# A change to a kernel

A Trainium2 kernel in Tile. Each change is traced through the code before it is run; then its result is given, and at the end why.

## The reference

~~~python
import jax, jax.numpy as jnp
from jax import lax
import numpy as np
D_MODEL = 2048
BATCH = 1
SEQ = 512
DEPTH = 2
DEC_BATCH = 8
DEC_SEQ = 1
PAST_LEN = 4096
PAGE_SIZE = 128
D_MIX = D_MODEL
CONV_WIDTH = D_MIX // 2
RET_WIDTH = D_MIX - CONV_WIDTH
CONV_K = 3
RET_HEADS = 4
RET_HEAD_DIM = RET_WIDTH // RET_HEADS
RET_CHUNK = 128
ROPE_BASE = 10000.0
PLE_DIM = 256
NORM_EPS = 1e-6
GN_EPS = 1e-6
IN_COLS = 4 * CONV_WIDTH + 4 * RET_WIDTH
kernel_name = "hybrid_conv_retention_decoder_step"
def rmsnorm(x, g):
    xf = x.astype(jnp.float32)
    y = xf * lax.rsqrt(jnp.mean(xf * xf, axis=-1, keepdims=True) + NORM_EPS)
    return (y * g.astype(jnp.float32)).astype(x.dtype)
def rope(x, pos):
    half = x.shape[-1] // 2
    inv = jnp.power(ROPE_BASE, -jnp.arange(half, dtype=jnp.float32) / half)
    ang = pos.astype(jnp.float32)[:, None] * inv[None, :]
    cos = jnp.cos(ang)[None, :, None, :]
    sin = jnp.sin(ang)[None, :, None, :]
    xf = x.astype(jnp.float32)
    x1, x2 = xf[..., :half], xf[..., half:]
    return jnp.concatenate([x1 * cos - x2 * sin, x1 * sin + x2 * cos], axis=-1)
def retention_log_gamma():
    return jnp.log1p(-jnp.exp2(-5.0 - jnp.arange(RET_HEADS, dtype=jnp.float32)))
def retention_chunk(S, q, k, v, log_gamma):
    L = q.shape[1]
    idx = jnp.arange(L, dtype=jnp.float32)
    diff = idx[:, None] - idx[None, :]
    decay = jnp.where(diff >= 0.0,
                      jnp.exp(log_gamma[:, None, None] * jnp.maximum(diff, 0.0)[None]),
                      0.0)
    scores = jnp.einsum('blhd,bmhd->bhlm', q, k) * decay[None]
    intra = jnp.einsum('bhlm,bmhe->blhe', scores, v)
    q_dec = jnp.exp(log_gamma[None, :] * (idx[:, None] + 1.0))
    inter = jnp.einsum('blhd,bhde->blhe', q, S) * q_dec[None, :, :, None]
    k_dec = jnp.exp(log_gamma[None, :] * (L - 1.0 - idx[:, None]))
    S_new = (jnp.exp(log_gamma * L)[None, :, None, None] * S
             + jnp.einsum('blhd,blhe->bhde', k * k_dec[None, :, :, None], v))
    return S_new, intra + inter
def retention(q, k, v, S0, log_gamma):
    B, L, H, Dk = q.shape
    C = RET_CHUNK if L % RET_CHUNK == 0 else L
    n = L // C
    def to_chunks(t):
        return t.reshape(B, n, C, H, t.shape[-1]).transpose(1, 0, 2, 3, 4)
    def step(S, qkv):
        qc, kc, vc = qkv
        return retention_chunk(S, qc, kc, vc, log_gamma)
    S_final, o = lax.scan(step, S0, (to_chunks(q), to_chunks(k), to_chunks(v)))
    o = o.transpose(1, 0, 2, 3, 4).reshape(B, L, H, v.shape[-1])
    return o, S_final
def short_conv(u, buf, w):
    L = u.shape[1]
    ext = jnp.concatenate([buf.astype(u.dtype), u], axis=1)
    y = w[0] * ext[:, 0:L]
    for j in range(1, CONV_K):
        y = y + w[j] * ext[:, j:j + L]
    return y, ext[:, -(CONV_K - 1):]
def split_projection(z):
    widths = [CONV_WIDTH] * 4 + [RET_WIDTH] * 4
    points = [int(s) for s in np.cumsum(widths)[:-1]]
    return jnp.split(z, points, axis=-1)
def trunk_layer(x, p_i, pos, conv_buf, ret_S, norm_g, w_in, conv_w, gn_g, w_out, w_pg, w_ple):
    Bsz, L, _ = x.shape
    h = rmsnorm(x, norm_g)
    z = h @ w_in
    b_c, c_c, x_c, g_c, q, k, v, g_r = split_projection(z)
    conv_y, new_buf = short_conv(c_c * x_c, conv_buf, conv_w)
    y_conv = b_c * conv_y * jax.nn.silu(g_c)
    q = rope(q.reshape(Bsz, L, RET_HEADS, RET_HEAD_DIM), pos)
    k = rope(k.reshape(Bsz, L, RET_HEADS, RET_HEAD_DIM), pos) * (RET_HEAD_DIM ** -0.5)
    v = v.reshape(Bsz, L, RET_HEADS, RET_HEAD_DIM).astype(jnp.float32)
    o, new_S = retention(q, k, v, ret_S.astype(jnp.float32), retention_log_gamma())
    mu = jnp.mean(o, axis=-1, keepdims=True)
    var = jnp.mean(jnp.square(o - mu), axis=-1, keepdims=True)
    o = ((o - mu) * lax.rsqrt(var + GN_EPS)).reshape(Bsz, L, RET_WIDTH)
    y_ret = (o * gn_g.astype(jnp.float32)).astype(x.dtype) * jax.nn.silu(g_r)
    x = x + jnp.concatenate([y_conv, y_ret], axis=-1) @ w_out
    x = x + jax.nn.sigmoid(x @ w_pg) * (p_i @ w_ple)
    return x, new_buf, new_S.astype(x.dtype)
def setup_inputs(seed: int = 0) -> dict:
    key = jax.random.key(seed)
    ks = jax.random.split(key, 16)
    f32 = jnp.float32
    return {
        "x_prompt": jax.random.normal(ks[0], (BATCH, SEQ, D_MODEL), f32),
        "x_sample": jax.random.normal(ks[1], (DEC_BATCH, DEC_SEQ, D_MODEL), f32),
        "state_conv": jax.random.normal(ks[2], (DEPTH, DEC_BATCH, CONV_K - 1, CONV_WIDTH), f32),
        "state_ret": 0.5 * jax.random.normal(ks[3], (DEPTH, DEC_BATCH, RET_HEADS, RET_HEAD_DIM, RET_HEAD_DIM), f32),
        "p_prompt": jax.random.normal(ks[4], (DEPTH, BATCH, SEQ, PLE_DIM), f32),
        "p_sample": jax.random.normal(ks[5], (DEPTH, DEC_BATCH, DEC_SEQ, PLE_DIM), f32),
        "norm_g": 1.0 + 0.02 * jax.random.normal(ks[6], (DEPTH, D_MODEL), f32),
        "w_in": jax.random.normal(ks[7], (DEPTH, D_MODEL, IN_COLS), f32) * D_MODEL ** -0.5,
        "conv_w": jax.random.normal(ks[8], (DEPTH, CONV_K, CONV_WIDTH), f32) * CONV_K ** -0.5,
        "gn_g": 1.0 + 0.02 * jax.random.normal(ks[9], (DEPTH, RET_WIDTH), f32),
        "w_out": jax.random.normal(ks[10], (DEPTH, D_MIX, D_MODEL), f32) * D_MIX ** -0.5,
        "w_pg": jax.random.normal(ks[11], (DEPTH, D_MODEL, D_MODEL), f32) * D_MODEL ** -0.5,
        "w_ple": jax.random.normal(ks[12], (DEPTH, PLE_DIM, D_MODEL), f32) * PLE_DIM ** -0.5,
        "final_g": 1.0 + 0.02 * jax.random.normal(ks[13], (D_MODEL,), f32),
    }
def reference(x_prompt, x_sample, state_conv, state_ret, p_prompt, p_sample,
              norm_g, w_in, conv_w, gn_g, w_out, w_pg, w_ple, final_g):
    pos_prompt = jnp.arange(SEQ, dtype=jnp.int32)
    pos_sample = PAST_LEN + jnp.arange(DEC_SEQ, dtype=jnp.int32)
    hp, hs = x_prompt, x_sample
    conv_p, ret_p, conv_s, ret_s = [], [], [], []
    for i in range(DEPTH):
        buf0 = jnp.zeros((BATCH, CONV_K - 1, CONV_WIDTH), x_prompt.dtype)
        S0 = jnp.zeros((BATCH, RET_HEADS, RET_HEAD_DIM, RET_HEAD_DIM), jnp.float32)
        hp, nb, nS = trunk_layer(hp, p_prompt[i], pos_prompt, buf0, S0,
                                 norm_g[i], w_in[i], conv_w[i], gn_g[i], w_out[i], w_pg[i], w_ple[i])
        conv_p.append(nb)
        ret_p.append(nS)
        hs, nb, nS = trunk_layer(hs, p_sample[i], pos_sample, state_conv[i], state_ret[i],
                                 norm_g[i], w_in[i], conv_w[i], gn_g[i], w_out[i], w_pg[i], w_ple[i])
        conv_s.append(nb)
        ret_s.append(nS)
    y_prompt = rmsnorm(hp, final_g)
    y_sample = rmsnorm(hs, final_g)
    return (y_prompt, y_sample, jnp.stack(conv_p), jnp.stack(ret_p), jnp.stack(conv_s), jnp.stack(ret_s))
_drawn_inputs = setup_inputs
def setup_inputs(seed=0):
    import zlib
    import numpy as np
    out = dict(_drawn_inputs(seed))
    spreads = {}
    factors = {'gn_g': 5.722, 'final_g': 2.753}
    for name, (base, spread) in spreads.items():
        noise = np.random.default_rng([zlib.crc32(name.encode()), seed]).standard_normal(out[name].shape)
        drawn = base * np.exp(spread * noise) if base else spread * noise
        out[name] = __import__('jax').numpy.asarray(drawn.astype(out[name].dtype))
    for name, factor in factors.items():
        out[name] = (out[name] * factor).astype(out[name].dtype)
    return out
~~~

## The kernel

This version passes the check below. Parts that the changes do not touch are left out, as marked.

~~~python
from contextlib import ExitStack
import concourse.bass as bass
import concourse.tile as tile
from concourse import mybir
from concourse._compat import with_exitstack
F32 = mybir.dt.float32
F32R = mybir.dt.float32r
AF = mybir.ActivationFunctionType
ALU = mybir.AluOpType
MUL, ADD, SUB = ALU.mult, ALU.add, ALU.subtract
P = 128
D = 2048
KT = D // P
DEPTH = 2
SEQ = 512
NS = 8
T = SEQ + NS
TH = T // 2
TF = 264
CW = 1024
CJ = CW // P
H = 4
HD = 256
# ... lines 24 to 30 stand in the diff
CHL = 3
# ... lines 32 to 50 stand in the diff
    return list(range(0, s, 2)) + list(range(1, s, 2)) + list(range(s, KT))
class Slots:
    def __init__(self, pool, n):
        self.pool = pool
        self.free = list(range(n))
        self.used = {}
        self.count = 0
    def get(self, dtype=F32):
        i = self.free.pop(0)
        self.count += 1
        t = self.pool.tile([P, T], dtype, tag=f"s{i}", name=f"slot{i}_{self.count}")
        self.used[id(t)] = (t, i)
        return t
    def getr(self):
        return self.get(F32R)
    def put(self, *slots):
# ... lines 67 to 86 stand in the diff
            self.count += 1
            self.freed[i : i + n] = [self.count] * n
class Banks:
    def __init__(self, pool, n):
        self.pool = pool
        self.free = list(range(n))
        self.used = {}
    def get(self, n=TH):
        i = self.free.pop(0)
        t = self.pool.tile([P, 512], F32, tag=f"g{i}", name="ps_g")[:, :n]
        self.used[id(t)] = (t, i)
        return t
    def put(self, *banks):
        for t in banks:
            self.free.append(self.used.pop(id(t))[1])
class Val:
    def __init__(self, done, ps=None, slot=None):
        self.finish, self.ps, self.slot = done, ps, slot
    def __iter__(self):
        if self.ps is None:
            yield slice(0, T), self.slot
        else:
            yield slice(0, TH), self.ps[0]
            yield slice(TH, T), self.ps[1]
    def done(self):
        if self.ps is None:
            self.finish(self.slot)
        else:
            self.finish(*self.ps)
# ... lines 116 to 122 stand in the diff
        t = self.x if n.start == 0 else self.y
        return t[:, :TH], t[:, TH:T]
@with_exitstack
def trunk_kernel(
    ctx: ExitStack,
    tc: tile.TileContext,
    xT, pT, wi, wo, wg, wp, fin, sconv, sret, vecs, cosT, sinT, dmask, ident_d,
    o_y, o_ys, o_yl, o_conv, o_retp, o_rets,
):
    nc = tc.nc
    V, S, G, PE, DMA = nc.vector, nc.scalar, nc.gpsimd, nc.tensor, nc.sync
    const = ctx.enter_context(tc.tile_pool(name="const", bufs=1))
    spool = ctx.enter_context(tc.tile_pool(name="slots", bufs=1))
    small = ctx.enter_context(tc.tile_pool(name="small", bufs=2))
    pg = ctx.enter_context(tc.tile_pool(name="pg", bufs=1, space=bass.MemoryType.PSUM))
    pr = ctx.enter_context(tc.tile_pool(name="pr", bufs=3, space=bass.MemoryType.PSUM))
# ... lines 139 to 145 stand in the diff
    def load(src):
        raw = raw_ring.get(src.shape[1] // P)
        DMA.dma_start(raw, src)
        return raw
    def split_w(raw, slot=False):
        n = raw.shape[1]
        hi, lo = (getr()[:, :n] if slot and not split_ring.fits(n // P) else split_ring.get(n // P) for _ in range(2))
        with tc.high_priority(offset=WPRIO):
            S.activation(hi, raw, AF.Copy)
            V.tensor_tensor(lo, raw, F(hi), SUB)
        return hi, lo
    def chunks(a, b, most=CH):
        n = (b - a + most - 1) // most
        e = [a + (b - a) * i // n for i in range(n + 1)] if n else [a]
        return list(zip(e, e[1:]))
    def parts(src, a, b, slot=False):
        raw = load(src[:, P * a : P * b])
        w = split_w(raw, slot)
        raw_ring.put(raw)
# ... lines 165 to 169 left out
    LEFT, RIGHT = slice(0, TH), slice(TH, T)
    def product(out, w, c, xs, start, stop, more=False):
        for i, (xh, xl) in enumerate(xs):
            m = slice(P * (c + i), P * (c + i) + P)
            mm3(out, w[0][:, m], w[1][:, m], xh, xl, start and i == 0, stop and i == len(xs) - 1, more)
    def at(ops, ks, n):
        return [ops[k].view(n) for k in ks]
    def acc(n):
        return [banks.get() for _ in range(n)]
    def aside():
        if later:
            later.pop(0)()
    def gemm(ops, src, s):
        ps = acc(2)
        ks = k_order(s)
        for a, b in chunks(0, KT):
            w = parts(src, a, b)
            for j in range(a, b):
                for h, n in enumerate((LEFT, RIGHT)):
# ... lines 189 to 199 stand in the diff
        def early(fn, *args):
            with tc.high_priority():
                fn(*args)
        def raws(src, first):
            w = raw_ring.get(q)
            for i, j in chunks(0, q, CHL):
                DMA.dma_start(w[:, P * i : P * j], src[:, P * (first + i) : P * (first + j)])
            return w
        def add(out, x, y, op):
            for i, j in chunks(0, q, CHA):
                n = slice(P * i, P * j)
                with tc.high_priority(offset=WPRIO):
                    V.tensor_tensor(out[:, n], x[:, n], y[:, n], op)
        def times(out, raw, xs, start, more):
            for i, j in chunks(0, q, CHS):
                w = split_w(raw[:, P * i : P * j])
                product(out, w, 0, xs[i:j], start and i == 0, j == q, more)
                split_ring.put(*w)
        def copy(out, ps):
            early(S.activation, out, ps, AF.Copy)
        def plus(out, x, y):
# ... lines 221 to 248 stand in the diff
            product(c, p1, 0, at(ops, range(i, j), RIGHT), first, last)
            product(a, p1, 0, at(ops, range(i, j), LEFT), False, last, True)
            split_ring.put(*p1)
            product(d, p0, 0, at(ops, range(i, j), LEFT), False, last, True)
            product(b, p0, 0, at(ops, range(i, j), RIGHT), False, last, True)
            split_ring.put(*p0)
        if c is not None:
            plus(z1[:, RIGHT], c, z1[:, RIGHT])
            banks.put(c)
        copy(z1[:, LEFT], a)
# ... lines 259 to 282 stand in the diff
        V.tensor_tensor(t12[:, RIGHT], f1[:, RIGHT], t12[:, LEFT], SUB)
        V.tensor_tensor(t34[:, LEFT], f1[:, RIGHT], f0[:, RIGHT], SUB)
# ... lines 285 to 302 stand in the diff
                V.tensor_tensor(lo, src[:, n], F(hi), SUB)
            else:
                S.activation(hi, src[:, n], AF.Identity, scale=g)
                V.scalar_tensor_tensor(lo, src[:, n], g, F(hi), MUL, SUB)
        if free_src:
            put(src)
        return op
    vec = const.tile([P, 160], F32, name="vec")
    def norm_g(l, k):
        return vec[:, 16 * l + k : 16 * l + k + 1]
# ... lines 313 to 324 left out
    ident = const.tile([P, P], F32, name="ident")
# ... lines 326 to 333 left out
    decay = const.tile([P, H, 3], F32, name="decay")
# ... lines 335 to 337 left out
    yc = dram.tile([DEPTH, CJ, P, T], F32, name="yc")
    x1s = dram.tile([DEPTH, KT, P, T], F32, name="x1s")
    x2s = dram.tile([DEPTH, KT, P, T], F32, name="x2s")
# ... lines 341 to 343 left out
    class Rms:
        def __init__(self):
            self.acc = get()
            self.n = 0
# ... lines 348 to 356 left out
        def root(self, n0=0, n1=T, ps=None):
# ... lines 358 to 361 left out
            for i, a in enumerate(starts):
# ... lines 363 to 369 left out
        def diagonal(self, r5p, n0=0, n1=T):
            dg = get()
            for i, a in enumerate(range(n0, n1, P)):
# ... lines 373 to 375 left out
        def spread(self, dg, n0=0, n1=T):
            rb = get()
            for a in range(n0, n1, SEQ):
                w = min(SEQ, n1 - a)
                ps = pr.tile([P, 512], F32, tag="r", name="ps_r2")
                PE.matmul(ps[:, :w], ones, dg[:, a : a + w], start=True, stop=True)
                S.activation(rb[:, a : a + w], ps[:, :w], AF.Copy)
            put(dg)
# ... lines 384 to 390 stand in the diff
        if b == 1:
            raw = raw_ring.get(3)
            DMA.dma_start(raw.rearrange("p (m n) -> p m n", n=P), wi[0, 0:3, :, :P].rearrange("m p n -> p m n"))
            DMA.dma_start(vec, vecs)
            x = get()
            for n in (LEFT, RIGHT):
                DMA.dma_start(x[:, n], xT[0, :, n])
            xs.append(x)
            w = split_w(raw)
            ws = [[t[:, P * m : P * m + P] for t in w] for m in range(3)]
        else:
            for i in range(max(b - a, 3)):
                if i < 3:
                    raws.append(load(wi[0, i, :, P * a : P * b]))
                if i < b - a:
                    x = get()
                    DMA.dma_start(x, xT[a + i])
                    xs.append(x)
# ... lines 409 to 435 stand in the diff
            DMA.dma_start(rc, cosT)
            DMA.dma_start(rs, sinT)
            with tc.high_priority():
# ... lines 439 to 445 left out
        def times(out, z, table):
            for n, v in z:
                V.tensor_tensor(out[:, n], v, table[:, n], MUL)
        def copied(ps):
            t = get()
            for n, v in zip((LEFT, RIGHT), ps):
                S.activation(t[:, n], v, AF.Copy)
            banks.put(*[v for v in ps if v is not over])
            return Val(put, slot=t)
        def rope(z0, z1):
            t1, t2, t3, t4 = get(), get(), get(), get()
            times(t1, z0, rc)
            times(t2, z0, rs)
            times(t3, z1, rs)
            times(t4, z1, rc)
            V.tensor_tensor(t1, t1, t3, SUB)
            V.tensor_tensor(t4, t4, t2, ADD)
            put(t2, t3)
            for z in (z0, z1):
                z.done()
            return [t1, t4]
        def silu(z):
            g = get()
            times(g, z, rb)
            z.done()
            S.activation(g, g, AF.Silu)
# ... lines 472 to 476 left out
        def sample_step(h, b):
            st, kb = get(), get()
            DMA.dma_start(st[:, :512], sret[l, h, b])
            DMA.dma_start(kb[:, :512], kq[l, h, b].rearrange("c d -> (c d)").partition_broadcast(P))
            S.activation(st[:, :512], st[:, :512], AF.Identity, scale=gam(h))
            k = kb[:, 256:512]
            for e in range(2):
                c = slice(256 * e, 256 * e + 256)
                V.scalar_tensor_tensor(st[:, c], k, vs[:, h, e, b : b + 1], st[:, c], MUL, ADD)
            DMA.dma_start(o_rets[l, h, b], st[:, :512])
            for e in range(2):
                c = slice(256 * e, 256 * e + 256)
# ... lines 489 to 513 stand in the diff
            return zs
        def aside_copy(h, i, tiles):
            for d, t in enumerate(tiles):
                DMA.dma_start(hs[l, h, i + d], t[:, :SEQ])
            put(*tiles)
        def retain(h):
            mt = 8 * h
            qks = small.tile([P, 4, 32], F32, tag="qks", name="qks")
            G.memset(qks, 0.0)
            if l == 0 and h == 0:
                q = rope(copied(first[0]), copied(first[1]))
            else:
                q = rope(*head(mt))
            for d in range(2):
# ... lines 528 to 534 stand in the diff
                S.activation(qks[:, 2 + d, :NS], kf[d][:, SEQ:T], AF.Copy)
            aside_copy(h, 2, kf)
            qkt = small.tile([P, 4, 32], F32, tag="qkt", name="qkt")
            V.transpose(qkt.rearrange("p a b -> p (a b)"), qks.rearrange("p a b -> p (a b)"))
            for g in range(4):
                DMA.dma_start(kq[l, h, :, :, 32 * g : 32 * g + 32], qkt[32 * g : 32 * g + NS])
            vf = []
            for e, z in enumerate(head(mt + 4)):
                t = z.slot if z.ps is None else copied(z.ps).slot
                V.scalar_tensor_tensor(vs[:, h, e, :], t[:, SEQ:T], 1.0 / 16, rb[:, SEQ:T], MUL, MUL)
                vf.append(t)
            aside_copy(h, 4, vf)
            todo.extend((h, b) for b in range(NS))
            gts = [silu(z) for z in head(mt + 6)]
            for e, gt in enumerate(gts):
                S.activation(gs[:, 2 * h + e], gt[:, SEQ:T], AF.Copy)
            aside_copy(h, 6, gts)
            later.extend(steps(h))
        def steps(h):
            e = {}
            def fetch(i, c):
                t = get()
                src = hs[l, h, i : i + 2, :, CK * c : CK * c + CK].rearrange("m p n -> p m n")
# ... lines 558 to 693 left out
            def s6():
                state(1)
                within(1)
# ... lines 697 to 703 stand in the diff
        r2 = get()
        V.tensor_tensor(r2, rb, rb, MUL)
        def again(src, k):
            x = get()
            DMA.dma_start(x, src[l, k])
            return x
        def retained(k):
            t = get()
            DMA.dma_start(t[:, :SEQ], ys[l, k])
            S.activation(t[:, SEQ:T], gs[:, k], AF.Copy)
            return t
# ... lines 715 to 730 stand in the diff
            times(u, zx, u)
            zx.done()
            S.activation(ncv[:, j, 0:2], u[:, SEQ - 2 : SEQ], AF.Copy)
            sv = ncv[:, j, 2:18].rearrange("p (b r) -> p b r", r=2)
            S.activation(sv[:, :, 0], scv[:, j, 1, :], AF.Copy)
            S.activation(sv[:, :, 1], u[:, SEQ:T], AF.Copy)
            t = get()
            S.activation(t, u, AF.Identity, scale=conv_w(l, 2, j))
            V.scalar_tensor_tensor(t[:, 1:SEQ], u[:, 0 : SEQ - 1], conv_w(l, 1, j), t[:, 1:SEQ], MUL, ADD)
            V.scalar_tensor_tensor(t[:, 2:SEQ], u[:, 0 : SEQ - 2], conv_w(l, 0, j), t[:, 2:SEQ], MUL, ADD)
            V.scalar_tensor_tensor(t[:, SEQ:T], scv[:, j, 1, :], conv_w(l, 1, j), t[:, SEQ:T], MUL, ADD)
# ... lines 742 to 794 stand in the diff
                z.done()
# ... lines 796 to 810 stand in the diff
            out = []
            for i in range(2):
                pe = get()
                for h, n in enumerate((LEFT, RIGHT)):
                    ps = pr.tile([P, 512], F32, tag="r", name="ps_p")
                    product(ps[:, :TH], w, 2 * i, at(pops, range(2), n), True, True)
                    S.activation(pe[:, n], ps[:, :TH], AF.Copy)
# ... lines 818 to 843 stand in the diff
                    S.activation(sg[:, n], v, AF.Sigmoid)
                z.done()
# ... lines 846 to 848 left out
                if l < DEPTH - 1 or m < SPILL:
                    DMA.dma_start(x2s[l, m + i], x)
# ... lines 851 to 862 stand in the diff
            wpl = parts(wp[l, m0 // 2], 0, 4)
            def wide(ps, n, xs, w, view):
                for i, (xh, xl) in enumerate(xs):
                    mm3(ps, xh[:, n], xl[:, n], view(w[0], i), view(w[1], i), i == 0 and w[2], i == len(xs) - 1 and w[3])
# ... lines 867 to 869 left out
            for i in range(tail):
                ps = pr.tile([P, 512], F32, tag="r", name="ps_p")
                product(ps[:, :TF], wpl, 2 * i, [(p.x[:, n0], p.y[:, n0]) for p in pops], True, True)
                pe = get()
                S.activation(pe[:, n0], ps[:, :TF], AF.Copy)
                pes.append(pe)
# ... lines 876 to 878 left out
            for j, n in enumerate(blocks):
                c = slice(PC * j, PC * j + PC)
                wide(ps_p[:, c], n, [(p.x, p.y) for p in pops], (*wpl, True, True), pe_view)
                for i in range(tail):
                    PE.transpose(ps_x[:, PC * j + P * i : PC * j + P * i + P], x2[m0 + i][:, n], ident)
            S.activation(pts[:, :512], ps_p, AF.Copy)
# ... lines 885 to 887 left out
            ws = [parts(wg[l, m0 + c // 4], c % 4 * 4, c % 4 * 4 + 4, True) for c in range(8)]
# ... lines 889 to 896 left out
            def update(x, pe, ps):
                sg = get()
                t = sg[:, : x.shape[-1]]
                S.activation(t, ps, AF.Sigmoid)
                banks.put(ps)
                V.tensor_tensor(t, t, pe, MUL)
                V.tensor_tensor(x, x, t, ADD)
                return sg, t
# ... lines 905 to 930 left out
            for j, n in enumerate(blocks):
                ps = banks.get(PC)
                for c, w in enumerate(ws):
                    xs = [(ops[2 * c + k].x, ops[2 * c + k].y) for k in range(2)]
# ... lines 935 to 955 left out
                if j == 0:
                    outputs(HEAD_OUTPUTS, KT)
                    V.tensor_tensor(few, few, rb[:, 256:TF].unsqueeze(1).broadcast_to([P, KT, NS]), MUL)
                    DMA.dma_start(o_ys, few)
            for j, n in enumerate(blocks):
                q = slice(j, j + 1)
                for g in range(0, m0, 4):
                    ps = pr.tile([P, 512], F32, tag="r", name="ps_y") if j and g else banks.get(512)
                    w = min(4, m0 - g)
                    for i in range(w):
                        PE.transpose(ps[:, P * i : P * i + P], x2[g + i][:, n], ident)
# ... lines 967 to 969 left out
                    else:
                        S.activation(o[:, : P * w], ps[:, : P * w], AF.Copy, scale=power[:, q])
                    if not (j and g):
                        banks.put(ps)
                    if w < 4:
                        c = slice(P * w, P * w + PC)
                        V.scalar_tensor_tensor(o[:, c], xts[:, PC * j : PC * j + PC], power[:, q], gain[:, :PC], MUL, MUL)
# ... lines 977 to 983 stand in the diff
    flat = osum.rearrange("p e h b -> p e (h b)")
    ps = pr.tile([P, 512], F32, tag="r", name="ps_sm")
# ... lines 986 to 989 left out
    for e in range(2):
        V.tensor_tensor(dl[:, e], flat[:, e], ps[:, :n], SUB)
    V.tensor_tensor(sq, dl, dl, MUL)
    ps = pr.tile([P, 512], F32, tag="r", name="ps_sv")
# ... lines 994 to 1001 left out
    for h in range(H):
# ... lines 1003 to 1005 left out
def kernel(**inputs):
# ... lines 1007 to 1014 left out
    def rows(w):
# ... lines 1016 to 1027 left out
    wi = tiles(a["w_in"])[:, order]
    mix = list(range(8, 16)) + list(range(8))
    wi = packed(wi, [h + c for h, c in zip(HEADS, CONVS)])
    wo = packed(tiles(a["w_out"])[:, :, :, mix], OUTS)
    wg = packed(tiles(a["w_pg"]), GATES)
# ... lines 1033 to 1035 left out
    xT = np.ascontiguousarray(np.concatenate([a["x_prompt"][0], a["x_sample"][:, 0]], 0).T).reshape(KT, P, T)
# ... lines 1037 to 1055 left out
    dmask = np.where(diff >= 0, np.exp(lg[:, None, None] * np.maximum(diff, 0)), 0.0).astype(f32)
# ... lines 1057 to 1062 left out
    args = {n: nc.dram_tensor(n, v.shape, F32, kind="ExternalInput").ap() for n, v in arrays.items()}
    args.update({n: nc.dram_tensor(n, s, F32, kind="ExternalOutput").ap() for n, s in outs.items()})
# ... lines 1065 to 1077 left out
~~~

## The check

Each version is built for the chip and then run in the instruction-level simulator with its race detector on. The run must end, and the outputs must be finite and agree with the reference within bounds. A version can fail by a data race, a semaphore race, a deadlock, NaN or inf, wrong values, a read of memory that it has not written, or a refusal by the build. The simulator fills memory that was never written with NaN and refuses most reads of bytes that still belong to an earlier tile. Tile gives a tile its slot at its first write; tiles of one tag take their slots in the order in which the code first writes them, while other ready work may be reordered; a deadlock over slots is found when the kernel is built.

## Change 1, to the kernel above

~~~diff
--- before.py
+++ after.py
@@ -24,7 +24,7 @@
 PLE = 256
 PAST = 4096
 EPS = 1e-6
-NSLOT = 74
+NSLOT = 75
 CH = 4
 CHS = 3
 CHA = 3
@@ -32,19 +32,23 @@
 CK = 256
 BUSY = 10**9
 HEAD_OUTPUTS = 8
-SPILL = 12
-SPILL_X = 0
-SPILL_Y = 0
-EARLY_OUT, EARLY_GATE, EARLY_NEXT = 7, 8, 10
+SPILL = 14
+SPILL_X = 14
+SPILL_Y = 7
+RESERVE_OUT = 8
+RESERVE_GATE = 8
+RESERVE_NEXT = 10
+MORE_HEAD, MORE_CONV, MORE_OUT, MORE_GATE = 2, 1, 2, 2
 ROOT = (0, 3)
 SPREAD = (0, 6)
-HEADS = [[0, 0, 0, 4, 6, 8, 8, 10, 8, 8, 8, 8, 8, 8, 8, 6], [4, 6, 6, 6, 6, 10, 8, 10, 10, 10, 10, 10, 10, 10, 10, 8]]
-CONVS = [[6, 8, 8, 14, 10, 14, 14, 14, 14, 14, 14, 14, 14, 14, 14, 4], [6, 10, 12, 14, 14, 14, 14, 14, 14, 14, 12, 14, 14, 14, 14, 4]]
-OUTS = [[0, 4, 8, 12, 14, 14, 14, 10], [0, 4, 8, 12, 14, 14, 14, 10]]
-GATES = [[2, 6, 4, 14, 14, 14, 10, 0], [2, 6, 6, 14, 14, 14, 12, 0]]
+HEADS = [[0, 0, 0, 4, 8, 12] + [14] * 10, [4, 8, 12] + [14] * 13]
+CONVS = [[14] * 2 + [16] * 14] * 2
+OUTS = [[4, 8, 12] + [16] * 5] * 2
+GATES = [[4, 8, 12] + [16] * 5, [4, 8, 12] + [14] * 4 + [0]]
 WPRIO = 20
 LATE = 0
-RAW, SPLIT = 36, 60
+RAW = 32
+SPLIT = 60
 def F(ap):
     return ap.bitcast(F32)
 def k_order(s):
@@ -67,20 +71,25 @@
         for t in slots:
             self.free.append(self.used.pop(id(t))[1])
 class Ring:
-    def __init__(self, pool, n, dtype, name):
+    def __init__(self, pool, n, dtype, name, step=1):
+        self.step = step
         self.mem = pool.tile([P, n * P], dtype, name=name)
         self.freed = [0] * n
         self.used = {}
         self.count = 0
+    def starts(self, n):
+        if self.step == 1:
+            return range(len(self.freed) - n + 1)
+        return range(0, len(self.freed) - n + 1, self.step if n > 4 else 4)
     def get(self, n):
-        _, i = min((max(self.freed[i : i + n]), i) for i in range(len(self.freed) - n + 1))
+        _, i = min((max(self.freed[i : i + n]), i) for i in self.starts(n))
         t = self.mem[:, P * i : P * (i + n)]
         assert max(self.freed[i : i + n]) < BUSY
         self.freed[i : i + n] = [BUSY] * n
         self.used[id(t)] = (t, i, n)
         return t
     def fits(self, n):
-        return min(max(self.freed[i : i + n]) for i in range(len(self.freed) - n + 1)) < BUSY
+        return min(max(self.freed[i : i + n]) for i in self.starts(n)) < BUSY
     def put(self, *parts):
         for t in parts:
             _, i, n = self.used.pop(id(t))
@@ -116,7 +125,7 @@
 class Op:
     def __init__(self, x, y, halves):
         self.x, self.y, self.halves = x, y, halves
-        self.slots = [x, y]
+        self.slots = [x] if y is None else [x, y]
     def view(self, n):
         if not self.halves:
             return self.x[:, n], self.y[:, n]
@@ -139,7 +148,7 @@
     dram = ctx.enter_context(tc.tile_pool(name="dram", bufs=1, space=bass.MemoryType.DRAM))
     slots = Slots(spool, NSLOT)
     get, getr, put = slots.get, slots.getr, slots.put
-    raw_ring = Ring(const, RAW, F32, "raw")
+    raw_ring = Ring(const, RAW, F32, "raw", 8)
     split_ring = Ring(const, SPLIT, F32R, "split")
     banks = Banks(pg, 5)
     later = []
@@ -189,11 +198,12 @@
                     product(ps[h], w, j - a, at(ops, ks[j : j + 1], n), j == 0, j == KT - 1)
             split_ring.put(*w)
         return Val(banks.put, ps=ps)
-    def strassen(ops, sums, src0, src1, s):
+    def strassen(x, src0, src1, s, step=None):
         q = s // 2
-        assert len(sums) >= q
+        ops = x.ops
         k1, k2 = at(ops, range(0, s, 2), LEFT), range(1, s, 2)
-        t1, t2, t3, t4 = ([t[i] for t in sums[:q]] for i in range(4))
+        t1, t2, t3, t4 = ([t[i] for t in x.sums[:q]] for i in range(4))
+        step = step or (lambda n: None)
         a, b, d = acc(3)
         c = banks.get() if s < KT else None
         z0, z1 = get(), get()
@@ -221,28 +231,35 @@
             early(V.tensor_tensor, out, x, y, ADD)
         w11 = raws(src0, 0)
         times(a, w11, k1, True, False)
+        step(1)
         copy(z0[:, LEFT], a)
         w21, w22 = raws(src1, 0), raws(src1, q)
         add(w11, w11, w21, SUB)
         add(w21, w21, w22, ADD)
         times(b, w21, t1, True, False)
+        step(2)
         copy(z1[:, RIGHT], b)
         add(w21, w22, w11, SUB)
         times(a, w21, t2, False, True)
+        step(3)
         copy(z0[:, RIGHT], a)
         w12 = raws(src0, q)
         add(w21, w12, w21, SUB)
-        times(d, w12, at(ops, k2, LEFT), True, False)
+        times(d, w12, at(ops, k2, LEFT), True, s == KT)
         raw_ring.put(w12)
+        step(4)
         aside()
         times(a, w11, t3, False, True)
         raw_ring.put(w11)
+        step(5)
         copy(z1[:, LEFT], a)
         plus(z1[:, RIGHT], z1[:, RIGHT], z1[:, LEFT])
         times(b, w21, at(ops, k2, RIGHT), False, True)
         raw_ring.put(w21)
+        step(6)
         times(a, w22, t4, False, True)
         raw_ring.put(w22)
+        step(7)
         for i, j in chunks(s, KT):
             first, last = i == s, j == KT
             p1, p0 = parts(src1, i, j), parts(src0, i, j)
@@ -259,24 +276,24 @@
         plus(z0[:, LEFT], d, z0[:, LEFT])
         plus(z0[:, RIGHT], b, z0[:, RIGHT])
         banks.put(a, d, b)
+        step(8)
         aside()
         return Val(put, slot=z0), Val(put, slot=z1)
-    def pair(ops, sums, src, m, s):
+    def pair(x, src, m, n, nxt=None):
+        s = x.rows[n]
+        last = n == len(x.rows) - 1 and nxt is not None
         if s:
-            return strassen(ops, sums, src[m], src[m + 1], s)
-        z0 = gemm(ops, src[m], s)
-        aside()
-        z1 = gemm(ops, src[m + 1], s)
-        aside()
-        return z0, z1
-    def release(ops, rest, sums=()):
-        for t in sums[max(rest, default=KT) // 2 :]:
-            put(*t[4])
-            t[4] = []
-        for k in range(0, min(rest, default=0), 2):
-            op = ops[k]
-            if op.halves and len(op.slots) == 2:
-                put(op.slots.pop())
+            z = strassen(x, src[m], src[m + 1], s, (lambda i: x.free(i, nxt)) if last else None)
+        else:
+            z0 = gemm(x.ops, src[m], s)
+            aside()
+            z1 = gemm(x.ops, src[m + 1], s)
+            aside()
+            z = z0, z1
+            if last:
+                x.free(8, nxt)
+        x.release(n + 1)
+        return z
     def operand_sums(f0, f1):
         t12, t34 = get(), get()
         V.tensor_tensor(t12[:, LEFT], f0[:, RIGHT], f0[:, LEFT], SUB)
@@ -285,18 +302,79 @@
         V.tensor_tensor(t34[:, RIGHT], f1[:, LEFT], t12[:, RIGHT], SUB)
         t12, t34 = split(t12), split(t34)
         return [t.view(n) for t in (t12, t34) for n in (LEFT, RIGHT)] + [t12.slots + t34.slots]
-    def free_ops(ops, sums):
-        for k in range(0, 2 * len(sums), 2):
-            put(*ops[k].slots)
-        for t in sums:
-            put(*t[4])
-        for k in range(KT):
-            if k % 2 or k >= 2 * len(sums):
-                put(*ops[k].slots)
-    def split(src, g=None, free_src=True, halves=False):
-        x, y = getr(), getr()
+    class Operands:
+        def __init__(self, rows, load, reserve=0, whole=False):
+            self.rows, self.load, self.reserve, self.whole = rows, load, reserve, whole
+            self.ops = [None] * KT
+            self.sums = []
+            self.ready = KT // 2 - 1
+            first = rows[0] // 2
+            self.todo = [(True, True)] * first + [(True, False)] * (KT // 2 - first)
+            self.todo = [(i, *t) for i, t in enumerate(self.todo)]
+            self.todo += [(i, False, True) for i in range(first, max(rows) // 2)]
+        def right(self, k, n=0):
+            return self.whole or min(self.rows[n:], default=0) <= k
+        def build(self):
+            i, plain, summed = self.todo.pop(0)
+            f = [self.load(k) for k in (2 * i, 2 * i + 1)]
+            if plain:
+                for j, k in enumerate((2 * i, 2 * i + 1)):
+                    halves = j == 0 and not self.whole and k < max(self.rows)
+                    self.ops[k] = split(f[j], free_src=False, halves=halves, right=not halves or self.right(k))
+            if summed:
+                self.sums.append(operand_sums(*f))
+            put(*f)
+        def fill(self, most=KT, reserve=None):
+            reserve = self.reserve if reserve is None else reserve
+            while self.todo and most and self.todo[0][0] < self.ready and len(slots.free) >= reserve + 6 + 3 * self.todo[0][2]:
+                self.build()
+                most -= 1
+        def finish(self):
+            self.ready = KT // 2
+            while self.todo and self.todo[0][1]:
+                self.build()
+        def release(self, n):
+            rest = self.rows[n:]
+            if not rest:
+                return
+            for t in self.sums[max(rest) // 2 :]:
+                put(*t[4])
+                t[4] = []
+            for k in range(0, KT, 2):
+                op = self.ops[k]
+                if op and op.halves and len(op.slots) == 2 and not self.right(k, n):
+                    put(op.slots.pop())
+        def free(self, i, nxt):
+            s = self.rows[-1]
+            if not self.whole:
+                for n in range(s // 2):
+                    x, y, t = self.ops[2 * n], self.ops[2 * n + 1], self.sums[n][4]
+                    if i == 1 and x.halves:
+                        put(*x.slots)
+                        x.slots = []
+                    if i == 3:
+                        put(*t[:2])
+                        del t[:2]
+                    if i == 6:
+                        put(*y.slots)
+                        y.slots = []
+                    if i == 7:
+                        put(*t)
+                        t.clear()
+            if i == 8:
+                self.drop()
+            nxt.fill()
+        def drop(self):
+            for op in self.ops:
+                put(*op.slots)
+                op.slots = []
+            for t in self.sums:
+                put(*t[4])
+                t[4] = []
+    def split(src, g=None, free_src=True, halves=False, right=True):
+        x, y = getr(), getr() if right else None
         op = Op(x, y, halves)
-        for n in (LEFT, RIGHT) if halves else (slice(0, T),):
+        for n in ((LEFT, RIGHT) if right else (LEFT,)) if halves else (slice(0, T),):
             hi, lo = op.view(n)
             if g is None:
                 S.activation(hi, src[:, n], AF.Copy)
@@ -384,7 +462,17 @@
             return rb
     over = pr.tile([P, 512], F32, tag="r", name="ps_r")[:, :TH]
     first = [acc(2), acc(2), acc(1) + [over]]
-    xs, ops = [], []
+    def scaled(src, l):
+        def load(k):
+            t = get()
+            DMA.dma_start(t, src[k])
+            S.activation(t, t, AF.Identity, scale=norm_g(l, k))
+            return t
+        return load
+    xs = []
+    X = Operands(HEADS[0][2:] + CONVS[0], scaled(xT, 0))
+    X.todo = [t for t in ((i, False, True) for i in range(max(X.rows) // 2))]
+    X.ready = KT // 2
     rms = Rms()
     for a, b in ((0, 1), (1, 4), (4, 8), (8, 12), (12, 16)):
         raws = []
@@ -409,27 +497,27 @@
             ws = [split_w(raw) for raw in raws]
             raw_ring.put(*raws)
         for k in range(a, b):
-            ops.append(split(xs[k], norm_g(0, k), free_src=False, halves=k % 2 == 0 and k < max(CONVS[0])))
+            X.ops[k] = split(xs[k], norm_g(0, k), free_src=False, halves=k % 2 == 0 and k < max(X.rows))
             for m in range(3):
                 for h, n in enumerate((LEFT, RIGHT)):
-                    product(first[m][h], ws[m], k - a, at(ops, [k], n), k == 0, k == KT - 1)
+                    product(first[m][h], ws[m], k - a, at(X.ops, [k], n), k == 0, k == KT - 1)
         if b == 1:
             raw_ring.put(raw)
             split_ring.put(*w)
             DMA.dma_start(ident, ident_d)
-            for h in range(H):
-                for n in range(2):
-                    DMA.dma_start(decay[:, h, n : n + 1], dmask[h, 0:1, 1 + P * n : 1 + P * n + P].rearrange("o p -> p o"))
-                DMA.dma_start(decay[:, h, 2:3], dmask[h, 0, CK : CK + 1].partition_broadcast(P))
         else:
             for w in ws:
                 split_ring.put(*w)
     for k in range(KT):
         rms.add(xs[k])
     put(*xs)
+    for h in range(H):
+        for n in range(2):
+            DMA.dma_start(decay[:, h, n : n + 1], dmask[h, 0:1, 1 + P * n : 1 + P * n + P].rearrange("o p -> p o"))
+        DMA.dma_start(decay[:, h, 2:3], dmask[h, 0, CK : CK + 1].partition_broadcast(P))
     for l in range(DEPTH):
         DMA.dma_start(scv, sconv[l])
-        y = [None] * KT
+        y = {}
         env = {}
         def prepare():
             rc, rs = get(), get()
@@ -489,25 +577,11 @@
                 V.tensor_tensor_reduce(k, st[:, c], kb[:, :256], 1.0, 0.0, MUL, ADD, osum[:, e, h, b : b + 1])
             put(st, kb)
         todo = []
-        sums = []
         res = xT if l == 0 else x2s[l - 1]
-        def more_sums(source, limit, n=2):
-            for i in range(len(sums), min(len(sums) + n, limit)):
-                sums.append(source(i))
-        def normed(i):
-            f = []
-            for k in (2 * i, 2 * i + 1):
-                t = get()
-                DMA.dma_start(t, res[k])
-                S.activation(t, t, AF.Identity, scale=norm_g(l, k))
-                f.append(t)
-            out = operand_sums(*f)
-            put(*f)
-            return out
+        skipped = 2 if l == 0 else 0
         def head(m):
-            zs = pair(ops, sums, wi[l], m, HEADS[l][m // 2])
-            release(ops, HEADS[l][m // 2 + 1 :] + CONVS[l], sums)
-            more_sums(normed, max(HEADS[l]) // 2)
+            zs = pair(X, wi[l], m, m // 2 - skipped)
+            X.fill(MORE_HEAD, 0)
             for _ in range(1 + m // 2 % 2):
                 if todo:
                     sample(*todo.pop(0))
@@ -528,7 +602,7 @@
                 S.activation(qks[:, d, :NS], q[d][:, SEQ:T], AF.Copy)
             aside_copy(h, 0, q)
             if l == 0 and h == 0:
-                kf = rope(copied(first[2]), gemm(ops, wi[l, mt + 3], 0))
+                kf = rope(copied(first[2]), gemm(X.ops, wi[l, mt + 3], 0))
             else:
                 kf = rope(*head(mt + 2))
             for d in range(2):
@@ -697,7 +771,7 @@
             def s7():
                 gate(1)
             return [s0, s1, s2, s3, s4, s5, s6, s7]
-        more_sums(normed, HEADS[l][0] // 2, HEADS[l][0] // 2)
+        X.fill(MORE_HEAD, 0)
         for h in range(H):
             retain(h)
         put(rc, rs)
@@ -715,16 +789,13 @@
         def mixer(k):
             if k < 8:
                 return retained(k)
-            return again(yc, k - 8) if k < 8 + SPILL_Y else y[k]
-        def out_op(k):
-            keep = 8 + SPILL_Y <= k < max(OUTS[l])
-            return split(mixer(k), free_src=not keep, halves=k % 2 == 0 and k < max(OUTS[l]))
+            return y.pop(k) if k in y else again(yc, k - 8)
+        O = Operands(OUTS[l], mixer, RESERVE_OUT)
         for j in range(CJ):
             mt = 32 + 4 * j
             if todo:
                 sample(*todo.pop(0))
-            zc, zx = pair(ops, sums, wi[l], mt, CONVS[l][2 * j])
-            release(ops, CONVS[l][2 * j + 1 :], sums)
+            zc, zx = pair(X, wi[l], mt, mt // 2 - skipped)
             u = get()
             times(u, zc, r2)
             zc.done()
@@ -742,53 +813,36 @@
             V.scalar_tensor_tensor(t[:, SEQ:T], scv[:, j, 0, :], conv_w(l, 0, j), t[:, SEQ:T], MUL, ADD)
             put(u)
             V.tensor_tensor(t, t, rb, MUL)
-            more_sums(normed, max(CONVS[l]) // 2, 1)
+            X.fill(MORE_CONV, 0)
             if todo:
                 sample(*todo.pop(0))
             if j == CJ - 1:
                 sample_norm(nc, small, pr, osum, onesd, half_neg, gs, lambda k: gn_g(l, k))
-            zg, zb = pair(ops, sums, wi[l], mt + 2, CONVS[l][2 * j + 1])
-            if j == CJ - 1:
-                nxt = [out_op(k) for k in range(EARLY_OUT)]
-            release(ops, CONVS[l][2 * j + 2 :], sums)
-            if j == CJ - 1:
-                free_ops(ops, sums)
+            zg, zb = pair(X, wi[l], mt + 2, mt // 2 + 1 - skipped, O)
             gt = silu(zg)
             V.tensor_tensor(t, t, gt, MUL)
             put(gt)
             times(t, zb, t)
             zb.done()
-            y[8 + j] = t
+            DMA.dma_start(yc[l, j], t)
             if j < SPILL_Y:
-                DMA.dma_start(yc[l, j], t)
                 put(t)
-            more_sums(normed, max(CONVS[l]) // 2, 1)
+            else:
+                y[8 + j] = t
+            X.fill(MORE_CONV, 0)
         DMA.dma_start(o_conv[l], ncv)
         put(rb, r2)
-        ops = nxt + [out_op(k) for k in range(EARLY_OUT, KT)]
-        sums = []
-        def mixed(i):
-            f = [mixer(k) for k in (2 * i, 2 * i + 1)]
-            out = operand_sums(*f)
-            put(*f)
-            return out
+        O.finish()
         tail = 2 if l == DEPTH - 1 else 0
-        most = max(GATES[l])
-        def gate_op(k):
-            src = again(x1s, k) if k < SPILL_X else x1[k]
-            return split(src, halves=k % 2 == 0 and k < most and not tail)
-        more_sums(mixed, OUTS[l][0] // 2, OUTS[l][0] // 2)
-        x1 = []
+        x1 = {}
+        def gate_in(k):
+            return x1.pop(k) if k in x1 else again(x1s, k)
+        Gt = Operands(GATES[l][: (KT - tail) // 2], gate_in, RESERVE_GATE, whole=bool(tail))
         for m in range(0, KT, 2):
             xs = [get(), get()]
             for i in range(2):
                 DMA.dma_start(xs[i], res[m + i])
-            zs = pair(ops, sums, wo[l], m, OUTS[l][m // 2])
-            if m == KT - 2:
-                nxt = [gate_op(k) for k in range(EARLY_GATE)]
-            release(ops, OUTS[l][m // 2 + 1 :], sums)
-            if m == KT - 2:
-                free_ops(ops, sums)
+            zs = pair(O, wo[l], m, m // 2, Gt)
             for i, (x, z) in enumerate(zip(xs, zs)):
                 for n, v in z:
                     V.tensor_tensor(x[:, n], v, x[:, n], ADD)
@@ -796,15 +850,15 @@
                 DMA.dma_start(x1s[l, m + i], x)
                 if m < SPILL_X:
                     put(x)
-            x1 += xs
-            more_sums(mixed, max(OUTS[l]) // 2)
+                else:
+                    x1[m + i] = x
+            O.fill(MORE_OUT, 0)
         pops = []
         for k in range(2):
             t = get()
             DMA.dma_start(t, pT[l, k])
             pops.append(split(t))
-        ops = nxt + [gate_op(k) for k in range(EARLY_GATE, KT)]
-        sums = []
+        Gt.finish()
         rms = Rms()
         def embed(m):
             w = parts(wp[l, m // 2], 0, 4)
@@ -818,26 +872,20 @@
                 out.append(pe)
             split_ring.put(*w)
             return out
-        def gated(i):
-            f = again(x1s, 2 * i), again(x1s, 2 * i + 1)
-            out = operand_sums(*f)
-            put(*f)
-            return out
-        def next_op(k):
-            src = again(x2s, k) if k < SPILL else x2[k]
-            return split(src, norm_g(l + 1, k), halves=k % 2 == 0 and k < max(CONVS[l + 1]))
-        more_sums(gated, GATES[l][0] // 2, GATES[l][0] // 2)
-        x2 = []
+        x2 = {}
+        def next_in(k, x2=x2, l=l):
+            if k not in x2:
+                return scaled(x2s[l], l + 1)(k)
+            t = x2.pop(k)
+            S.activation(t, t, AF.Identity, scale=norm_g(l + 1, k))
+            return t
+        X = None if tail else Operands(HEADS[l + 1] + CONVS[l + 1], next_in, RESERVE_NEXT)
         for m in range(0, KT - tail, 2):
             pes, xs = embed(m), [again(x1s, m), again(x1s, m + 1)]
-            zs = pair(ops, sums, wg[l], m, GATES[l][m // 2])
+            zs = pair(Gt, wg[l], m, m // 2, X)
             if m == KT - 2:
-                nxt = [next_op(k) for k in range(EARLY_NEXT)]
-            release(ops, GATES[l][m // 2 + 1 :], sums)
-            if m == KT - 2:
-                free_ops(ops, sums)
                 put(*pops[0].slots, *pops[1].slots)
-            more_sums(gated, most // 2)
+            Gt.fill(MORE_GATE, 0)
             for i, (pe, z) in enumerate(zip(pes, zs)):
                 x, sg = xs[i], get()
                 for n, v in z:
@@ -851,12 +899,14 @@
                 rms.add(x)
                 if m < SPILL:
                     put(x)
-            x2 += xs
+                else:
+                    x2[m + i] = x
         if tail:
-            for t in sums:
+            for t in Gt.sums:
                 put(*t[4])
-            x2[:SPILL] = [again(x2s, k) for k in range(SPILL)]
-            x2 += [again(x1s, KT - tail), again(x1s, KT - 1)]
+            ops = Gt.ops
+            x2.update({k: again(x2s, k) for k in range(KT - tail) if k not in x2})
+            x2.update({k: again(x1s, k) for k in range(KT - tail, KT)})
             m0, n0 = KT - tail, slice(0, TF)
             blocks = [slice(a, a + P) for a in range(TF, T, P)]
             PC = tail * P
@@ -977,7 +1027,7 @@
                     DMA.dma_start(o_yl[j, :, P * g : P * g + 512], o[:, :512])
                     put(o)
         if l < DEPTH - 1:
-            ops = nxt + [next_op(k) for k in range(EARLY_NEXT, KT)]
+            X.finish()
 def sample_norm(nc, small, pr, osum, onesd, half_neg, gs, gn):
     V, G, PE = nc.vector, nc.gpsimd, nc.tensor
     n = H * NS
~~~

### Trace

1. The diff in order:
- Constants: NSLOT 74 to 75, RAW 36 to 32, SPLIT 60 unchanged; new spill limits, reserves, MORE_* counts and row tables.
- `Ring`: aligned starts (step 8 for n > 4, else 4), used by the raw ring.
- `Op` may have one slot (`y` None).
- `strassen` takes an Operands object and calls `step(1..8)`. `assert len(sums) >= q` is gone. `times(d, ...)` passes `s == KT` as `more`.
- `pair` ends with `x.free` and `x.release`.
- `Operands` replaces the lists of ops and sums. `fill` builds only under a condition on `slots.free`.
- `split` gains `right`.
- Layer 0: X gets 8 sums to do; the decay loads move.
- Heads, convs, out and gate loops: `X.fill`, `O.fill`, `Gt.fill`; `y`, `x1` and `x2` become dicts that spill to yc, x1s, x2s.
- Tail: `x2.update`, `ops = Gt.ops`.

2. Space. Slots: 75 × 2080 = 156000 bytes against 153920. Raw: 16384 against 18432. The sum grows by 32 bytes. The sizes of the other tiles are partly left out, so the total cannot be formed; growth is tiny.

3. Raw ring. With s = 16, q = 8: w11, w21, w22, w12 are live together, 4 × 8 = 32, at starts 0, 8, 16, 24. With q = 7, `range(0, 26, 8)` gives the same four starts. `raw_ring.put(w22)` precedes `parts(...)` in the leftover loop, so that get finds room.

4. Are operands put before their last use in `free`? At i = 1 the even ops go; `k1` is read only by `times(a, w11, k1, ...)`, just before. At i = 3 `t[:2]` is the t12 pair; t1 and t2 were read by then. At i = 6 the odd ops go, after `times(b, w21, at(ops, k2, RIGHT), ...)`. At i = 7 t34 goes, after t4. The leftover loop reads only k ≥ s, which `drop` holds until step 8. These puts follow the last reads.

5. One-slot ops: `right` is false only where every remaining row count exceeds k. The RIGHT view of an even op is taken only for k ≥ s, so a missing `y` is never viewed.

6. `more=True` on d when s = 16: d then has only that one group, with start and stop set in it. mm3 is left out, so the flag's effect cannot be checked; d needs no other term there.

7. Spilled reads. The early build of O reads k ≤ 13, since `self.ready = KT // 2 - 1` blocks pair 7. Rows k = 8..13 come from yc, written by `DMA.dma_start(yc[l, j], t)` for j ≤ 5. gs is finished by `sample_norm` before that pair. The early build of Gt reads x1s rows 0..13, each stored first. X reads x2s, which layer 0 stores for every m. Tile orders these DRAM accesses.

8. With the assert gone, do the sums always reach q when a row needs them? `fill` builds a sum only if `len(slots.free) >= reserve + 6 + 3`, that is 9 with reserve 0. If that fails nothing is raised: `x.sums[:q]` is merely shorter, and `xs[i:j]` in `times` yields fewer products. Each loop has to be counted.

9. Layer 0 gates, rows [4, 8, 12, 16...]. Held at `Gt.fill`: pops 4, `rms.acc` 1, pes 2, xs 2, z0 and z1 2, so 11. After pair 2 the remaining minimum is 16, so all even ops are at one slot: 24. Sums 6 × 4 = 24. Used 59, free 16: the seventh sum is built (free 12), then the eighth (free 8). Eight exist for s = 16. This closes.

10. Layer 1 gates, tail = 2, `whole=True`. Rows are `GATES[1][:7]` = [4, 8, 12, 14, 14, 14, 14]. `halves` is false and `right` returns True, so every op keeps two slots: 32 throughout. `first` = 2, so `finish` leaves two sums; sums 2..6 remain in `todo` behind plain pair 7, which `ready` blocks until `finish`.
- After pair 0: 32 + 8 + 11 = 51, free 24; two built, four sums.
- After pair 1: 32 + 16 + 11 = 59, free 16; one built, free 12; another built, six sums.
- Pair 2, s = 12, needs 6: satisfied.
- After pair 2: 32 + 24 + 11 = 67, free 75 − 67 = 8. The condition 8 >= 9 is false; nothing is built.
- Pair 3, s = 14, needs q = 7 and has 6.

11. Could one of those 11 be free at that point? Inside this loop pops are put only under `if m == KT - 2`, which the tail loop (m up to 12) never reaches. `rms.acc` is taken in `__init__` and must carry the running sum. `release` drops sums only past max(rest) // 2 = 7. The old unguarded build from 67 peaked at 67 + 7 = 74 (f 2, t12 and t34 2, two splits with one put between), exactly the old NSLOT. The count of 67 agrees with the constant.

12. Consequence in pair 3: `chunks(0, 7, 3)` gives (0,2), (2,4), (4,7). For the t1 call the last slice `xs[4:7]` has two entries, not three. `product` still sets stop on the last entry present, so the group closes normally. The seventh term of t1, t2, t3 and t4 is missing, while `k1` and `k2` have all seven. z0 and z1 lose the cross terms of rows 12 and 13. Pairs 4, 5 and 6 meet the same 67 and lose the same terms. `last` is false because nxt is None, so `free` never indexes `self.sums[6]` and no IndexError appears.

13. Other places: X in both layers ends at 16 rows, and the heads give the free slots for the eighth sum; O holds fewer slots at its fill, partly because z is done first. The left-out tail lines that use `x2` cannot be checked against a dict.

14. Weighing: the certain fault is the refused seventh sum in the last layer's gates. Finite but incomplete products feed `AF.Sigmoid` for output rows 6 to 13, so y_prompt and y_sample should be far off. It does not depend on schedule. The forecast is wrong values; the left-out aside steps leave some chance of an earlier build failure over slots.

Verdict before the run: it gives wrong values (chance of passing: 5 in 100).

### Result

The version gave wrong values.

~~~text
output 0 (1, 512, 2048): relative error 3.528e-02 (under 2e-2 is asked for); farthest at (0, 456, 1130): -4.212856292724609 for -1.76259446144104
output 1 (8, 1, 2048): relative error 4.318e-02 (under 2e-2 is asked for); farthest at (5, 0, 787): -2.1363422870635986 for -3.7732462882995605
output 2 (2, 1, 2, 1024): relative error 2.208e-06 (under 2e-2 is asked for); farthest at (1, 0, 1, 1013): -4.906925678253174 for -4.906905174255371
output 3 (2, 1, 4, 256, 256): relative error 2.189e-06 (under 2e-2 is asked for); farthest at (1, 0, 3, 106, 68): -1.066459059715271 for -1.0664681196212769
output 4 (2, 8, 2, 1024): relative error 9.912e-07 (under 2e-2 is asked for); farthest at (1, 3, 1, 634): 1.8040744066238403 for 1.8040865659713745
output 5 (2, 8, 4, 256, 256): relative error 1.769e-07 (under 2e-2 is asked for); farthest at (1, 6, 2, 185, 44): -0.19511258602142334 for -0.19511137902736664
~~~

## Trying a fix

Steps 10 to 12 found it: only outputs 0 and 1 fail (3.528e-02, 4.318e-02), both past layer 1's gates, where 8 free slots refuse the seventh sum. `Gt.fill` must come after `z.done()` and the spills, as `O.fill` does; the table stays.

~~~diff
--- before.py
+++ after.py
@@ -886,5 +886,4 @@
             if m == KT - 2:
                 put(*pops[0].slots, *pops[1].slots)
-            Gt.fill(MORE_GATE, 0)
             for i, (pe, z) in enumerate(zip(pes, zs)):
                 x, sg = xs[i], get()
@@ -902,4 +901,5 @@
                 else:
                     x2[m + i] = x
+            Gt.fill(MORE_GATE, 0)
         if tail:
             for t in Gt.sums:
~~~

After pair 2 of layer 1, `z0`, `z1` and the spilled `xs` are back, and likely both `pes`: 32 + 24 + 5 = 61 held, 14 free, so 14 >= 9 builds the seventh sum. Pair 3 then holds 65 + 4 + 2 = 71 of 75, leaving four for `sg` and likely a temporary of `rms.add`. Layer 0 only gains room. The remaining risk is a fault in the tail or in layer 1's output product, hidden behind the same two outputs. Chance of passing: 88 in 100.

The patched version passed the check.

The pass confirms the cause: moving one line brought outputs 0 and 1 within bounds. The move cures the fault, as the seventh sum is built before pair 3; the pass does not show the forecast slot counts. It gives up building the gate sums before the updates. `fill` still refuses silently, so restoring `assert len(x.sums) >= q` in `strassen` would stop the build where a row lacks sums. The patched version was not run on a chip.

## Why change 1 failed

The rule stands in the code: `fill` builds a sum only while `len(slots.free) >= reserve + 6 + 3 * self.todo[0][2]`, and otherwise returns silently; `x.sums[:q]` then comes up short without an error. The earlier kernel built sums unconditionally in `more_sums` and had `assert len(sums) >= q`. A chip would be harmed as well, since the built program itself lacks those matmuls (not run).

The trace in hindsight. Step 10 decided it: "75 − 67 = 8. The condition 8 >= 9 is false". Recounted, it holds, as do steps 11 and 12. Step 13 already pointed to the cure, since O fills after its z is done.

The correct state outputs settle that layer 0's X, out rows and gates, and the pairs of layer 1's X that feed the states, had their sums, as steps 9 and 13 expected. Layer 1's q pairs, gate pairs of X and out pairs reach only outputs 0 and 1, and the pass of the patched version settles those. The state outputs also ease step 6, which rested on the left-out `mm3`, since layer 0 runs s = 16 with that flag. The doubts about `x2` in the left-out tail lines and about an earlier build failure are closed: the run reached its outputs, and the patched version passed. No second fault showed.

To carry over. When an unconditional build of operands becomes one gated on free slots, count the slots held at each gate and check that the consumer's required count is reached. A list slice that comes up short drops terms without an error.
